# A change to a kernel

A Trainium2 kernel in raw Bass. Each change is traced through the code before it is run; then its result is given, and at the end why.

## The inputs

From the reference program:

~~~python
D_MODEL = 1024
BATCH = 1
SEQ = 512
DEPTH = 2
DEC_BATCH = 1
DEC_SEQ = 32
PAST_LEN = 1024
CHUNK = 64
Q_BLOCK = 128
N_MEM = 256
EPS = 1e-6
NEG_BIG = -1e30
EXP_CLIP = 80.0
FOX_HEADS = 8
FOX_DIM = 64
FOX_BIAS_INIT = 2.0
MLA_HEADS = 4
MLA_Q_RANK = 384
MLA_KV_RANK = 256
MLA_NOPE = 128
MLA_ROPE = 64
MLA_V = 128
ROPE_THETA = 10000.0
HG_HEADS = 4
HG_DK = 128
HG_DV = 128
X_HEADS = 4
X_DIM = 128
D_FF = 4 * D_MODEL
N_BRANCH = 3
BRANCH_W = 512
IN_SIZES = (FOX_HEADS * FOX_DIM, FOX_HEADS * FOX_DIM, FOX_HEADS * FOX_DIM, FOX_HEADS,
            MLA_Q_RANK, MLA_KV_RANK, MLA_ROPE,
            HG_HEADS * HG_DK, HG_HEADS * HG_DK, HG_HEADS * HG_DV, HG_HEADS * HG_DV,
            D_MODEL, D_MODEL, D_MODEL)
D_IN = sum(IN_SIZES)
kernel_name = 'hybrid_streaming_encoder_step'
~~~

The reference program's inputs, by name, type and shape:

~~~text
x_prompt: float32 [1, 512, 1024]
x_sample: float32 [1, 32, 1024]
cache_fox_k: float32 [2, 1, 1024, 8, 64]
cache_fox_v: float32 [2, 1, 1024, 8, 64]
cache_fox_logf: float32 [2, 1, 1024, 8]
cache_mla_ckv: float32 [2, 1, 1024, 256]
cache_mla_kpe: float32 [2, 1, 1024, 64]
state_hgrn: float32 [2, 1, 4, 128, 128]
cache_mem_k: float32 [2, 1, 256, 4, 128]
cache_mem_v: float32 [2, 1, 256, 4, 128]
mem_prompt: float32 [1, 256, 1024]
w_in: float32 [2, 1024, 7368]
b_fox: float32 [2, 8]
g_mla_q: float32 [2, 384]
w_mla_uq: float32 [2, 384, 768]
g_mla_kv: float32 [2, 256]
w_mla_ukv: float32 [2, 256, 1024]
g_hgrn_out: float32 [2, 128]
lb_hgrn: float32 [2, 512]
w_branch: float32 [2, 3, 512, 1024]
w_out: float32 [2, 1024, 1024]
w_xq: float32 [2, 1024, 512]
w_mem_k: float32 [2, 1024, 512]
w_mem_v: float32 [2, 1024, 512]
w_xo: float32 [2, 512, 1024]
w_up: float32 [2, 1024, 4096]
w_down: float32 [2, 4096, 1024]
g_norm: float32 [2, 6, 1024]
~~~

## The kernel

This version passes the check below. Parts that the changes do not touch are left out, as marked.

~~~python
from contextlib import ExitStack
import numpy as np
import concourse.bass as bass
from concourse import mybir
F32 = mybir.dt.float32
F32R = mybir.dt.float32r
U8 = mybir.dt.uint8
ALU = mybir.AluOpType
ACT = mybir.ActivationFunctionType
AX = mybir.AxisListType
P = 128
D_MODEL, SEQ, DEPTH, DEC_SEQ, PAST_LEN = 1024, 512, 2, 32, 1024
CHUNK, N_MEM, EPS, NEG_BIG, EXP_CLIP = 64, 256, 1e-6, -1e30, 80.0
FOX_HEADS, FOX_DIM = 8, 64
MLA_HEADS, MLA_Q_RANK, MLA_KV_RANK, MLA_NOPE, MLA_ROPE, MLA_V = 4, 384, 256, 128, 64, 128
ROPE_THETA = 10000.0
HG_HEADS, HG_DIM = 4, 128
X_HEADS, X_DIM = 4, 128
D_FF = 4 * D_MODEL
NT = SEQ + DEC_SEQ
HALF = NT // 2
TB = SEQ // P
KT = D_MODEL // P
MT = MLA_KV_RANK // P
QT = MLA_Q_RANK // P
# ... lines 26 to 32 stand in the diff
C_CKV = C_CQ + MLA_Q_RANK
C_KPE = C_CKV + MLA_KV_RANK
C_HQ = C_KPE + MLA_ROPE
C_HF, C_HI, C_HG = C_HQ + 512, C_HQ + 1024, C_HQ + 1536
C_GATE = C_HQ + 2048
K_ID, K_ONES, K_CAUSAL, K_CHUNK, K_SAMPLE, K_ROT = 0, 128, 256, 384, 512, 544
K_COS, K_SIN, K_RESET, K_SEL = 672, 672 + NT, 672 + 2 * NT, 672 + 3 * NT
K_HEAD = K_SEL + 256
K_END = K_HEAD + FOX_HEADS
V_NORM, V_CQ, V_CKV, V_HG, V_LB, V_ROWS = 0, 48, 51, 53, 54, 62
LEVELS = [64, 32, 16, 8, 4, 2, 1]
NL = len(LEVELS) + 1
LOW_ROWS = 32
BIG, SMALL = 2.0 ** 60, 2.0 ** -60
assert PAST_LEN % CHUNK == 0 and DEC_SEQ <= CHUNK
class Turns:
    def __init__(self):
        self.fills, self.uses, self.of, self.layer = {}, {}, {}, None
    def add(self, bank, name, parts=1):
        name = (self.layer, name)
        assert name not in self.of, name
# ... lines 54 to 60 stand in the diff
    "kpe": (1, 0), "qpe": (1, 1), "rot": (1, 2), ("mla", -1): (1, 3), ("mla", 1): (1, 4), ("mlas", "S"): (1, 5),
    ("mlas", "PV"): (1, 6), ("mla", "feat"): (1, 7),
    "hi": (2, 0), "hi 2": (2, 1), "kd": (2, 6), "hg": (2, 7)}
HG_GATE, HG_GATE_AT = 2, (4, 6)
def memory_name(i):
    return ("memk", "memv")[i // 4], i % 4
def weight_slots():
    s = []
    def w_in(col, n, name):
        s.extend(("w_in", 0, KT, col + P * i, P, [(name, i)]) for i in range(n))
    def gates(b):
        w_in_gate = C_GATE + D_MODEL * b
        s.extend(("w_in", 0, KT, w_in_gate + P * m, P, [("gate", b, m)]) for m in range(KT))
    def branch(b):
        for j in range(KT // 2):
            s.append((f"w_branch{b}", 0, 4, 256 * j, 256, [("br", b, 2 * j), ("br", b, 2 * j + 1)]))
            for i in MEMORY_AT.get((b, j), ()):
                memory(i)
    def memory(i):
        kind = ("memk", "memv")[i // 4]
        s.append(("w_mem_" + kind[3], 0, KT, P * (i % 4), P, [(kind, i % 4)]))
    w_in(C_FQ, 4, "fq"), w_in(C_FK, 4, "fk"), w_in(C_FF, 1, "ff"), w_in(C_FV, 4, "fv")
    gates(0), branch(0)
# ... lines 84 to 88 left out
    for n in range(KT):
        s.append(("w_out", 0, KT, P * n, P, [("out", n)]))
        for i in MEMORY_AT.get(("out", n), ()):
# ... lines 92 to 98 left out
SLOTS = weight_slots()
SLOT_OF = {name: n for n, s in enumerate(SLOTS) for name in s[5]}
N_SLOTS = len(SLOTS)
THIRDS = {("fq", 2): "TO", ("xq", 2): "TO", ("up", 0, 2): "TO",
# ... lines 103 to 112 left out
END_BANKS = ("T", "O", "A0", "A1")
def prompt_units(heads):
    return [(qb, h) for qb in range(TB) for h in range(heads)]
def plan_layer(t, count, layer):
    t.layer = layer
    def gemm(*names):
        for n in names:
            if n in THIRDS:
                t.add(THIRDS[n][0], (n, 0)), t.add(THIRDS[n][1], (n, 1))
                continue
            t.add(f"G{count['g'] % 2}", n)
            count["g"] += 1
    def tr(name):
        t.add("TO"[count["t"] % 2], name)
        count["t"] += 1
    def stat(k):
        t.add("A0", ("stat", k, 0)), t.add("A1", ("stat", k, 1))
    def tokens(kind):
        for tb in range(TB + 1):
            tr((kind, "tok", tb))
# ... lines 133 to 135 left out
    def attention(kind, heads):
        n = TB * heads
        gate((kind, -1))
        for i in range(n + 3):
            if i < n:
                t.add(SCORE_BANKS[i % 3], (kind, "S", i))
            if 2 <= i <= n + 1:
                gemm((kind, "PT", i - 2))
            if i >= 3 and (i - 3) % heads == 0:
                t.add("O", (kind, "O", (i - 3) // heads), heads)
            if i in PREPARED[kind]:
                gemm(PREPARED[kind][i])
            gate((kind, i))
    def sample(kind, banks=("A0", "A1", "T"), batches=3):
        for b in banks:
            t.add(b, (kind, "S", b))
        gate((kind, "S"))
        for j in range(batches):
            tr((kind, "PT", j))
        t.add("A0", (kind, "PV"))
        gate((kind, "PV"))
    def to_features(kind):
        for f in range(4):
            tr((kind, "feat", f))
        gate((kind, "feat"))
    def branch(b, memory=False):
        for j in range(KT // 2):
# ... lines 163 to 169 stand in the diff
    gemm(*[("fq", n) for n in range(4)], *[("fk", n) for n in range(4)], ("ff", 0), *[("fv", n) for n in range(4)])
# ... lines 171 to 178 stand in the diff
            t.add(b, (("foxs", g), "S", b))
        gate((("foxs", g), "S"))
        if g == 0:
            gemm(*[("foxs", 1, "KT", j) for j in range(4)])
        for j in range(3):
            tr((("foxs", g), "PT", j))
        t.add("A0", (("foxs", g), "PV"))
        gate((("foxs", g), "PV"))
    to_features("fox")
    branch(0)
    gemm(*[("cq", n) for n in range(QT)])
    gemm(("ckv", 0))
    stat(1)
    gemm(*[("ckv", n) for n in range(1, MT)], ("kpe", 0))
    gate("kpe")
    stat(2)
    t.add("A0", ("rot", 0, 0)), t.add("A1", ("rot", 0, 1))
    gemm(*[("qn", h) for h in range(4)], ("qpe", 0), ("qpe", 1))
    gate("qpe")
    for j in (1, 2):
        t.add("A0", ("rot", j, 0)), t.add("A1", ("rot", j, 1))
    gate("rot")
    tokens("ckv")
# ... lines 202 to 207 left out
    t.add("A1", ("mlas", "o"))
# ... lines 209 to 212 left out
    tokens("hi")
    for h in range(HG_HEADS + 1):
        for lv in range(NL):
            if h < HG_HEADS:
                gemm(("hgA", h, lv))
            if h and lv == HG_STEP_U:
                t.add("A0", ("hg", "U", h - 1)), t.add("A1", ("hg", "Us", h - 1))
            if h and lv == HG_STEP_O:
                tr(("hg", "O", h - 1)), tr(("hg", "Os", h - 1))
            if h < HG_HEADS and lv in HG_GATE_AT:
                a = HG_GATE_AT.index(lv)
                t.add(("A0", "A1")[a], (("gate", 2, HG_GATE + h), a))
        if h < HG_HEADS:
            tr(("hg", "kdT", h)), tr(("hg", "kdTs", h))
# ... lines 227 to 231 left out
    for n in range(KT):
        gemm(("out", n), *[memory_name(i) for i in MEMORY_AT.get(("out", n), ())])
    for kind in ("memk", "memv"):
        for b in range(MB):
            tr((kind, "tok", b))
# ... lines 237 to 245 left out
    for g in range(MLP_GROUPS):
        gemm(*[("up", g, n) for n in range(KT)])
        if g == MLP_GROUPS - 1 and layer + 1 < DEPTH:
            tr(("vec",))
        gemm(*[("down", g, n) for n in range(KT)])
    stat(7)
def plan_program():
# ... lines 253 to 255 left out
    for j in range(2 * (TB + 1)):
        t.add(END_BANKS[j % 4], ("x", j))
    t.add("T", ("vec",))
# ... lines 259 to 261 left out
    for j in range(2 * (TB + 1)):
        t.add(END_BANKS[j % 4], ("y", j))
    return t
def hybrid_encoder(nc, A, O):
    with ExitStack() as ctx:
# ... lines 267 to 281 left out
        raw = sb("w_raw", [P, RAW, KT * P])
        w_hi, w_lo = sb("w_hi", [P, SPLIT, KT * P], F32R), sb("w_lo", [P, SPLIT, KT * P], F32R)
        cst = sb("constants", [P, K_END])
# ... lines 285 to 297 left out
        M = alternatives(
            4 * RW,
            [("U", [P, KT, NT], F32)],
            [("fk_s", [DEC_SEQ, 512], F32), ("fo_tok", [P, TB, 512], F32), ("ncums", [FOX_HEADS, CACHED], F32),
             ("ncum_parts", [P, SEQ], F32R)])
        m_area = sb("m_area", [P, RW])
        R = alternatives(
# ... lines 305 to 308 left out
            [("fvT", [P, 4, NT], F32)],
# ... lines 310 to 322 left out
        S = alternatives(
            None,
            [("x_tok", [P, TB, D_MODEL], F32), ("xs_tok", [DEC_SEQ, D_MODEL], F32), ("mask32", [P, NL, P], F32)],
            [("fq", [P, FOX_HEADS, NT], F32), ("fk", [P, 4, NT], F32), ("fv_tok", [P, TB, 512], F32),
             ("fv_s", [DEC_SEQ, 512], F32), ("fk_tok", [P, TB, 512], F32),
             ("foS", [P, 4, DEC_SEQ], F32), ("fq_new", [P, FOX_HEADS, DEC_SEQ], F32),
             ("flogT", [FOX_HEADS, NT], F32), ("flogf", [P, TB + 1, FOX_HEADS], F32), ("clogf", [P, CB, FOX_HEADS], F32)],
            [("ckv", [P, MT, NT], F32), ("wukv", [P, MT, 1024], F32),
             ("qn", [P, 4, NT], F32), ("qpe", [P, 2, NT], F32), ("kn", [P, 4, SEQ], F32),
# ... lines 332 to 361 left out
        ident, ones = cst[:, K_ID:K_ID + P], cst[:, K_ONES:K_ONES + P]
        COS, SIN = cst[:, K_COS:K_COS + NT], cst[:, K_SIN:K_SIN + NT]
        SEL = cst[0:FOX_HEADS, K_SEL:K_SEL + 256]
# ... lines 365 to 367 left out
        raw_arrived = [sem(f"raw_arrived_{r}") for r in range(RAW)]
        high_split, weights_split = sem("high_split"), sem("weights_split")
        vector_chain, scalar_chain = sem("vector_chain"), sem("scalar_chain")
# ... lines 371 to 390 left out
        ident_loaded, consts_loaded = sem("ident_loaded"), sem("consts_loaded")
# ... lines 392 to 413 left out
        def emptied(eng, name, l=None):
            bank, _, uses, _ = turn(name, l)
            eng.wait_ge(EMPTIED[bank], uses + 1)
# ... lines 417 to 431 left out
        def pieces(name):
            if name in THIRDS:
                return [((name, a), bank_of((name, a))[:, 0:HALF], slice(a * HALF, (a + 1) * HALF)) for a in range(2)]
            return [(name, g_tile(name), slice(0, NT))]
# ... lines 436 to 458 left out
        def source(l, matrix, row, kt, col, cols):
            if matrix.startswith("w_branch"):
                w = A["w_branch"][l:l + 1, int(matrix[-1])]
            else:
                w = A["w_in" if matrix == "kpe" else matrix][l:l + 1]
            w = w.rearrange("a r c -> (a r) c")
            return w[row:row + P * kt, col:col + cols].rearrange("(k p) c -> p k c", p=P)
        def load_slot(sp, l, s):
            matrix, row, kt, col, cols, _ = SLOTS[s]
            at = N_SLOTS * l + s
            r = at % RAW
            if at >= RAW:
                sp.wait_ge(weights_split, at - RAW + 1)
            dst = raw[:, r, :].rearrange("p (k c) -> p k c", k=kt)
            src = source(l, matrix, row, kt, col, cols)
            if matrix == "kpe":
                sp.dma_start(dst[:, :, 0:MLA_ROPE], src).then_inc(raw_arrived[r], 16)
                sp.dma_start(dst[:, :, MLA_ROPE:P], src).then_inc(raw_arrived[r], 16)
            else:
                sp.dma_start(dst, src).then_inc(raw_arrived[r], 16)
        def raw_value(at):
            twice = [N_SLOTS * l + SLOT_OF["kpe", 0] for l in range(DEPTH)]
            return 16 * (at // RAW + 1) + 16 * sum(k <= at and k % RAW == at % RAW for k in twice)
        def load(eng, dst, src, key):
            eng.dma_start(dst, src).then_inc(DMA[key], 16)
        def layer_of(name, l):
            return A[name][l:l + 1]
        def sp_vectors(sp, l):
            v = layer_of("g_norm", l).rearrange("a g (t p) -> (a g t) p", p=P)
            load(sp, vecs[V_NORM:V_CQ, :], v, "vecs")
            load(sp, vecs[V_CQ:V_CKV, :], layer_of("g_mla_q", l).rearrange("a (t p) -> (a t) p", p=P), "vecs")
            load(sp, vecs[V_CKV:V_HG, :], layer_of("g_mla_kv", l).rearrange("a (t p) -> (a t) p", p=P), "vecs")
            load(sp, vecs[V_HG:V_LB, :], layer_of("g_hgrn_out", l), "vecs")
            load(sp, vecs[V_LB:V_ROWS, :], A["lb_hgrn"].rearrange("l (t p) -> (l t) p", p=P), "vecs")
        def sp_columns(sp, l):
            load(sp, bfox[:, :], layer_of("b_fox", l).rearrange("a h -> h a"), "columns")
            load(sp, lbsel[:, :], A["lb_select"][l:l + 1].rearrange("a p d -> (a p) d"), "columns")
# ... lines 496 to 502 stand in the diff
                        sp.wait_ge(x_ready, since(x_ready, 0))
                    else:
                        for j in range(2 * (TB + 1) - 4, 2 * (TB + 1)):
                            emptied(sp, ("x", j), l="in")
                    sp.dma_start(x_kept, x[:, :, :]).then_inc(DMA["x_out"], 16)
                if s == SLOT_OF["out", 4]:
                    emptied(sp, ("br", 2, KT - 1)), emptied(sp, ("br", 2, KT - 2))
                    sp.wait_ge(DMA["x_out"], since(DMA["x_out"], 16))
                    sp.dma_start(x[:, :, :], x_kept).then_inc(DMA["x_back"], 16)
                if l + 1 < DEPTH and s == SLOT_OF["up", 1, 0]:
                    sp_vectors(sp, l + 1), sp_columns(sp, l + 1)
        def split_slot(pool, l, s):
            at = N_SLOTS * l + s
            pool.wait_ge(raw_arrived[at % RAW], raw_value(at))
            if at >= SPLIT:
                filled(pool, last_piece(SLOTS[s - SPLIT][5][-1]), l=l - (s < SPLIT))
            nc.gpsimd.tensor_copy(w_hi[:, at % SPLIT, :], raw[:, at % RAW, :]).then_inc(high_split, 1)
            pool.wait_ge(high_split, at + 1)
            nc.gpsimd.tensor_tensor(w_lo[:, at % SPLIT, :], raw[:, at % RAW, :],
                                    w_hi[:, at % SPLIT, :].bitcast(F32), ALU.subtract).then_inc(weights_split, 1)
        def level_view(tile, lv):
            w = 2 * LEVELS[lv]
            return tile[:, 0:SEQ if w > DEC_SEQ else NT].rearrange("p (b w) -> p b w", w=w)
# ... lines 526 to 544 left out
        def pool_layer(pool, l):
            for s in range(N_SLOTS):
# ... lines 547 to 550 left out
        def slot_weights(pe, name):
            s = SLOT_OF[name]
            at = N_SLOTS * layer_now[0] + s
# ... lines 554 to 557 left out
            return [w[:, at % SPLIT, :].rearrange("p (k c) -> p k c", k=kt)[:, :, c:c + P] for w in (w_hi, w_lo)]
# ... lines 559 to 588 left out
        def norm_products(pe, k, names, hi, lo, base):
# ... lines 590 to 593 left out
            for t in range(KT):
                pe.wait_ge(h_lo_ready, since(h_lo_ready, base + t + 1))
                for name, G, (whi, wlo) in zip(names, banks, split):
                    for a in range(2):
                        c = slice(a * HALF, (a + 1) * HALF)
# ... lines 599 to 608 left out
        def half_product(pe, name, a, hi, lo):
            whi, wlo = slot_weights(pe, name)
            dst = bank_free(pe, (name, a))[:, 0:HALF]
            c = slice(a * HALF, (a + 1) * HALF)
# ... lines 613 to 638 left out
        def tokens(pe, kind, tiles):
            for tb in range(TB + 1):
                c0, c1 = (P * tb, P * tb + P) if tb < TB else (SEQ, NT)
                bank = bank_free(pe, (kind, "tok", tb))
                at = 0
                for tile in tiles:
                    rows = tile.shape[0]
                    last = pe.transpose(bank[0:c1 - c0, at:at + rows], tile[:, c0:c1], ident[0:rows, 0:rows])
                    at += rows
                last.then_inc(fill_sem((kind, "tok", tb)), 1)
# ... lines 649 to 654 left out
                    scores(pe, qb, h, dst).then_inc(fill_sem((kind, "S", i)), 1)
# ... lines 656 to 691 left out
        def memory_transposes(pe, j):
            if j == 0:
                pe.wait_ge(DMA["mem"], since(DMA["mem"], 16))
            transposes(pe, ("memT", j), [(S["mem_tok"][:, b, P * (2 * j + f):P * (2 * j + f) + P], 256 * f + P * b)
                                         for f in range(2) for b in range(MB)])
        def memory_products(pe, at):
            for i in MEMORY_AT.get(at, ()):
                if i == 0:
                    emptied(pe, ("memT", 3)), emptied(pe, ("memT", 2))
# ... lines 701 to 708 left out
                    for i in range(4):
                        memory_transposes(pe, i)
                memory_products(pe, (b, n // 2))
        def fox_cached_v(g):
            return R["fVc"] if g == 0 else S["fk_tok"][:, :, :].rearrange("p a (b c) -> p (a b) c", b=2)
        def chunks(name_banks):
            return list(zip(name_banks, (0, 512, 1024), (512, 1024, CACHED)))
        def pe_fox(pe):
            fq, fk = S["fq"], S["fk"]
            norm_products(pe, 0, (("fq", 0), ("fq", 1)), r_hi, r_lo, XG0)
            third_product(pe, ("fq", 2), r_hi, r_lo)
            gemm(pe, ("fq", 3), r_hi, r_lo)
            for n in range(4):
                gemm(pe, ("fk", n), r_hi, r_lo)
            gemm(pe, ("ff", 0), h_hi, h_lo, wait_h=H0)
            for n in range(4):
                gemm(pe, ("fv", n), h_hi, h_lo)
            emptied(pe, ("fk", 3))
            tokens(pe, "fk", [fk[:, n, :] for n in range(4)])
            pe.wait_ge(ff_vector, since(ff_vector, 2))
            for tb in range(TB + 1):
                c0, c1 = (P * tb, P * tb + P) if tb < TB else (SEQ, NT)
# ... lines 731 to 736 stand in the diff
                bank = bank_free(pe, name)
                for b in range(4):
# ... lines 739 to 746 stand in the diff
            def scores(pe, qb, h, dst):
                n = dst.shape[1]
                pe.matmul(dst, head_rows[:, h:h + 1].to_broadcast([P, P]), M["ncum_parts"][:, 0:n],
                          start=True, stop=True)
                return pe.matmul(dst, fq[:, h, P * qb:P * qb + P], fk[:, h // 2, 0:n],
                                 start=False, stop=True, skip_group_check=True)
            def cached_keys(name):
                _, g, _, j = name
                f, half = j // 2, j % 2
                if j == 0:
                    pe.wait_ge(DMA["foxc"], since(DMA["foxc"], 32 + 32 * g))
                transposes(pe, name, [(R["fKc"][:, 4 * half + b, P * f:P * f + P], P * b) for b in range(4)])
            attention(pe, "fox", scores, lambda b, h: S["fv_tok"][:, b, 64 * h:64 * h + 64], FOX_DIM, cached_keys)
            for g in range(2):
                kind = ("foxs", g)
                for j in (2, 3):
                    emptied(pe, ("foxs", g, "KT", j))
                for bank, c0, c1 in chunks(("A0", "A1", "T")):
                    dst = bank_free(pe, (kind, "S", bank))
                    pe.matmul(dst[:, 0:c1 - c0], SEL[:, P * g:P * g + P], M["ncums"][:, c0:c1],
                              start=True, stop=True)
                    for f in range(2):
                        k = R["fKT"][:, f, c0:c1] if c0 < PAST_LEN else fk[:, 2 * g + f, SEQ:NT]
                        q = S["fq_new"][:, :, :].rearrange("p h n -> p (h n)")
# ... lines 771 to 773 left out
                    last.then_inc(fill_sem((kind, "S", bank)), 1)
# ... lines 775 to 781 left out
                for f in range(2):
# ... lines 783 to 787 left out
                    last = pe.matmul(out, S["fv_s"][:, c:c + P], PTs[0:DEC_SEQ, CB, 64 * f:64 * f + 64],
# ... lines 789 to 793 left out
        def rot(pe, j, tile):
            for a in range(2):
                name = ("rot", j, a)
                pe.matmul(bank_free(pe, name)[:, 0:HALF], cst[:, K_ROT:K_ROT + P], tile[:, a * HALF:(a + 1) * HALF],
                          start=True, stop=True).then_inc(fill_sem(name), 1)
        def pe_mla(pe):
# ... lines 800 to 831 left out
            tokens(pe, "ckv", [ckv[:, 0, :], ckv[:, 1, :], kpe[0:MLA_ROPE, :]])
            pe.wait_ge(DMA["wukv"], since(DMA["wukv"], 16))
            for h in range(4):
                G = bank_free(pe, ("kn", h))
                for c in range(MT):
                    last = pe.matmul(G[:, 0, :], wukv[:, c, 256 * h:256 * h + P], ckv[:, c, 0:SEQ],
# ... lines 838 to 853 left out
            def latent(name):
# ... lines 855 to 864 left out
                else:
                    emptied(pe, ("mlas", "wukT", 0)), emptied(pe, ("mlas", "wukT", 1))
                    dst = one_bank(bank_free(pe, name))
                    for c in range(MT):
                        for h in range(4):
                            last = pe.matmul(dst[:, P * c + 32 * h:P * c + 32 * h + 32],
                                             R["wukT"][:, h, P * c:P * c + P], qn[:, h, SEQ:NT], start=True, stop=True)
# ... lines 872 to 874 left out
            for bank, c0, c1 in chunks(("A0", "A1", "T")):
                dst = bank_free(pe, ("mlas", "S", bank))
                old = c0 < PAST_LEN
                for c in range(MT):
                    k = R["ckvT"][:, c, c0:c1] if old else ckv[:, c, SEQ:NT]
                    pe.matmul(dst[:, 0:c1 - c0], R["qabs"][:, c, :], k, start=c == 0, stop=c == MT - 1)
                for j in range(4):
                    r = 64 * (j % 2)
                    k = R["kpeT"][r:r + 64, c0:c1] if old else kpe[r:r + 64, SEQ:NT]
                    last = pe.matmul(dst[32 * j:32 * j + 32, 0:c1 - c0], qpe[r:r + 64, j // 2, SEQ:NT], k,
# ... lines 885 to 906 left out
        def pe_hgrn(pe):
# ... lines 908 to 913 left out
            tokens(pe, "hi", [R["hviT"][:, n, :] for n in range(4)])
            emptied(pe, ("hi", "tok", TB)), emptied(pe, ("hi", "tok", TB - 1))
            def products(h, lv):
# ... lines 917 to 928 left out
                if diagonal or LEVELS[lv] < DEC_SEQ:
                    last = pe.matmul(G[0:DEC_SEQ, 1, 0:DEC_SEQ], k[:, SEQ:NT], q[:, SEQ:NT], start=True, stop=True)
# ... lines 931 to 941 left out
            def outputs(h):
# ... lines 943 to 958 left out
                pe.matmul(dst[0:DEC_SEQ, 0:P], R["hqd"][:, SEQ:NT], R["hS0"][:, h, :], start=False, stop=True) \
                    .then_inc(fill_sem(("hg", "Os", h)), 1)
            for h in range(HG_HEADS + 1):
# ... lines 962 to 970 left out
                if h < HG_HEADS:
# ... lines 972 to 974 left out
                    transposes(pe, ("hg", "kdTs", h), [(kd[:, SEQ:NT], 0)])
# ... lines 976 to 987 left out
        def pe_layer(pe):
# ... lines 989 to 1016 left out
            for j in range(4):
                last = pe.matmul(dst[32 * j:32 * j + 32, 0:N_MEM], xq[:, j, SEQ:NT], S["xsKT"][:, j, :],
# ... lines 1019 to 1043 left out
        def act_code():
# ... lines 1045 to 1111 left out
                            scale=SCALE[kind], accum_out=rsum[:, i:i + 1]).then_inc(empty_sem((kind, "S", i)), 1)
# ... lines 1113 to 1149 left out
            def o_high(act, kind):
                copy(r_hi[:, 0:4, SEQ:NT], O_S[kind][:, :, :]).then_inc(o_hi_ready, 1)
                for f in range(4):
                    name = (kind, "feat", f)
                    filled(act, name)
                    copy(r_hi[:, f, 0:SEQ], bank_of(name)).then_inc(o_hi_ready, 1)
            def memory_high(act, j):
                name = ("memT", j)
# ... lines 1158 to 1167 left out
            def memory_keep(act, at):
                for i in MEMORY_AT.get(at, ()):
# ... lines 1170 to 1195 left out
            def act_fox(act, l):
# ... lines 1197 to 1206 left out
                for m in range(4):
                    evacuate(act, ("fv", m), both(R["fvT"][:, m, :]))
# ... lines 1209 to 1212 left out
                emptied(act, ("fv", "tok", TB)), emptied(act, ("fv", "tok", TB - 1))
                store(act, "fox_v", l, S["fv_tok"][:, :, :], S["fv_s"][:, :], "v_out")
# ... lines 1215 to 1274 left out
            def act_hgrn(act, l):
# ... lines 1276 to 1340 left out
                for h in range(HG_HEADS):
                    for lv, half in enumerate(LEVELS):
                        i = h * len(LEVELS) + lv
                        n_tok = SEQ if 2 * half > DEC_SEQ else NT
# ... lines 1345 to 1358 left out
                        if lv == 5:
# ... lines 1360 to 1362 left out
                            lcp = hf[:, h, 0:SEQ].rearrange("p (b w) -> p b w", w=P)
# ... lines 1364 to 1379 left out
                load(act, S["mem_tok"][:, :, :], A["mem_prompt"][0].rearrange("(b p) c -> p b c", p=P), "mem")
# ... lines 1381 to 1438 left out
        def dve_code():
            n = [3]
            V = nc.vector
            def step(v, ins):
                n[0] += 1
                ins.then_inc(vector_chain, 1)
                v.wait_ge(vector_chain, n[0])
            def square_add(v, k, tiles, t):
                v.wait_ge(square_ready, since(square_ready, SQ0[k] + t + 1))
                first = tiles[:, 0, :] if t == 1 else acc
                ins = V.tensor_tensor(acc, first, tiles[:, t, :], ALU.add)
                if t < NORMS[k] - 1:
                    step(v, ins)
# ... lines 1452 to 1464 left out
            def post(v, k, gcol, tmp, *then):
                v.wait_ge(rs_ready, since(rs_ready, k + 1))
                for t in range(KT + 2):
# ... lines 1468 to 1471 left out
                    if 1 <= t <= KT:
                        v.wait_ge(vector_chain, n[0] - 1 if t < KT else n[0])
                        V.tensor_tensor(x[:, t - 1, :], x[:, t - 1, :], tmp[:, t - 1, :], ALU.add).then_inc(x_ready, 1)
                    if t >= 2 and then:
                        x_low(v, t - 2, *then)
            def to_tokens(v, kind, prompt, sample, cols):
                for tb in range(TB + 1):
                    name = (kind, "tok", tb)
                    filled(v, name)
                    dst = prompt[:, tb, 0:cols] if tb < TB else sample[:, 0:cols]
                    V.tensor_copy(dst, bank_of(name)[0:dst.shape[0], 0:cols]).then_inc(empty_sem(name), 1)
            def attention(v, kind, mask, dv):
                heads = HEADS[kind]
                units = prompt_units(heads)
                def outputs(qb):
# ... lines 1487 to 1491 left out
                    step(v, V.reciprocal(inv, rsum[:, qb * heads:(qb + 1) * heads]))
# ... lines 1493 to 1496 left out
                for i, (qb, h) in enumerate(units):
# ... lines 1498 to 1500 left out
                    if mask is not None:
                        diag = bank[:, nk - P:nk]
                        step(v, V.tensor_tensor(diag, diag, mask, ALU.add))
                    ins = V.tensor_reduce(negmax[:, i:i + 1], bank[:, 0:nk], AX.X, ALU.max, negate=True)
                    if SCALE[kind] != 1.0:
                        step(v, ins)
# ... lines 1507 to 1512 left out
            def sample(v, kind, n_keys, masked):
# ... lines 1514 to 1516 left out
                if masked:
                    new = SCORES[:, PAST_LEN:CACHED]
                    step(v, V.tensor_tensor(new, new, cst[:, K_SAMPLE:K_SAMPLE + DEC_SEQ], ALU.add))
                ins = V.tensor_reduce(negmax[:, 63:64], SCORES[:, 0:n_keys], AX.X, ALU.max, negate=True)
                if SCALE[kind] != 1.0:
                    step(v, ins)
# ... lines 1523 to 1526 left out
                step(v, V.tensor_reduce(rinv[:, 62:63], rsum[:, 60:60 + len(banks)], AX.X, ALU.add))
                step(v, V.reciprocal(rinv[:, 63:64], rinv[:, 62:63]))
                Ps = SBUF_P[kind][0]
                V.tensor_scalar_mul(Ps[:, 0:n_keys], Ps[:, 0:n_keys], rinv[:, 63:64]).then_inc(sample_probs, 1)
            def o_low(v, kind):
                v.wait_ge(o_hi_ready, since(o_hi_ready, OHI[kind] + 1))
                step(v, V.tensor_tensor(r_lo[:, 0:4, SEQ:NT], O_S[kind][:, :, :], r_hi[:, 0:4, SEQ:NT].bitcast(F32),
                                        ALU.subtract))
                for f in range(4):
                    name = (kind, "feat", f)
                    v.wait_ge(o_hi_ready, since(o_hi_ready, OHI[kind] + f + 2))
                    V.tensor_tensor(r_lo[:, f, 0:SEQ], bank_of(name), r_hi[:, f, 0:SEQ].bitcast(F32), ALU.subtract) \
                        .then_inc(empty_sem(name), 1)
            def memory_low(v, j):
                name = ("memT", j)
# ... lines 1542 to 1554 left out
            def merge(v, b):
                for m in range(KT):
# ... lines 1557 to 1561 left out
                    else:
                        step(v, V.tensor_tensor(both(g), g_tile(name), both(g), ALU.mult))
                        V.tensor_tensor(U[:, m, :], U[:, m, :], g, ALU.add).then_inc(empty_sem(name), 1)
# ... lines 1565 to 1574 left out
            def queries(v, m):
                for part, _, _ in pieces(("fq", m)):
                    filled(v, part)
                for part, src, c in pieces(("fq", m)):
                    for j in range(2):
                        r = slice(64 * j, 64 * j + 64)
                        ins = V.scalar_tensor_tensor(like(S["fq"][r, 2 * m + j, c], src), src[r], FOX_DIM ** -0.5,
# ... lines 1582 to 1597 left out
                        V.scalar_tensor_tensor(U[:, t, :], x[:, t, :], gT(V_NORM + t, V_NORM + t + 1), rs,
                                               ALU.mult, ALU.mult).then_inc(h32_ready, 1)
                    if t:
                        low(v, t - 1, H0, U)
            def lower_bound(v):
                v.wait_ge(DMA["columns"], since(DMA["columns"], 32))
                l0, l1 = gT(V_LB, V_LB + 4), gT(V_LB + 4, V_LB + 8)
                step(v, V.tensor_tensor(small[:, 16:20], l0, l1, ALU.max))
                step(v, V.tensor_tensor(small[:, 0:4], l0, small[:, 16:20], ALU.subtract))
                V.tensor_tensor(small[:, 4:8], l1, small[:, 16:20], ALU.subtract).then_inc(hz_vector, 1)
                v.wait_ge(hz_scalar, since(hz_scalar, 1))
                step(v, V.tensor_tensor(small[:, 16:20], small[:, 8:12], small[:, 12:16], ALU.add))
                step(v, V.reciprocal(small[:, 20:24], small[:, 16:20]))
                step(v, V.tensor_tensor(small[:, 8:12], small[:, 8:12], small[:, 20:24], ALU.mult))
                step(v, V.tensor_tensor(small[:, 12:16], small[:, 12:16], small[:, 20:24], ALU.mult))
                step(v, V.tensor_scalar(small[:, 16:20], small[:, 8:12], lbsel[:, 0:1], None, ALU.mult))
                step(v, V.scalar_tensor_tensor(small[:, 24:28], small[:, 12:16], lbsel[:, 1:2], small[:, 16:20],
                                               ALU.mult, ALU.add))
                step(v, V.tensor_scalar(small[:, 28:32], small[:, 24:28], -1.0, 1.0, ALU.mult, ALU.add))
            def dve_fox(v):
                e0, e1, flog = eg[0:FOX_HEADS, 0, :], eg[0:FOX_HEADS, 1, :], S["flogT"][:, :]
                step(v, V.memset(M["ncum_parts"][:, :].bitcast(F32), 0.0))
                emptied(v, ("ff", 0))
                V.scalar_tensor_tensor(e0, flog, -1.0, flog, ALU.mult, ALU.max).then_inc(ff_vector, 1)
                v.wait_ge(ff_scalar, since(ff_scalar, 1))
                V.scalar_tensor_tensor(flog, flog, 0.0, e1, ALU.min, ALU.subtract).then_inc(ff_vector, 1)
                to_tokens(v, "fk", S["fk_tok"], M["fk_s"], 512)
                for tb in range(TB + 1):
                    rows = P if tb < TB else DEC_SEQ
                    name = ("flogf", tb)
                    filled(v, name)
                    V.tensor_copy(S["flogf"][0:rows, tb, :], bank_of(name)[0:rows, 0:FOX_HEADS]) \
                        .then_inc(empty_sem(name), 1)
                v.wait_ge(ff_vector, since(ff_vector, 2))
                step(v, V.memset(e0, 1.0))
                parts, ncums = M["ncum_parts"], M["ncums"]
                step(v, V.tensor_tensor_scan(e1[:, 0:SEQ], e0[:, 0:SEQ], flog[:, 0:SEQ], 0.0, ALU.mult, ALU.subtract))
                high = parts[0:FOX_HEADS, :]
# ... lines 1636 to 1641 stand in the diff
                    init = 0.0 if j == 0 else ncums[:, 511:512]
                    V.tensor_tensor_scan(ncums[:, 512 * j:512 * j + 512], e0[:, 0:512], bank_of(name)[0:FOX_HEADS, :],
                                         init, ALU.mult, ALU.subtract).then_inc(empty_sem(name), 1)
                    emptied(v, name)
                V.tensor_tensor_scan(ncums[:, PAST_LEN:CACHED], e0[:, 0:DEC_SEQ], flog[:, SEQ:NT],
                                     ncums[:, PAST_LEN - 1:PAST_LEN], ALU.mult, ALU.subtract).then_inc(ncum_ready, 1)
                for j in range(2):
                    r = slice(64 - 64 * j, 128 - 64 * j)
# ... lines 1650 to 1656 stand in the diff
                for g in range(2):
                    sample(v, ("foxs", g), CACHED, True)
                    gate(v, (("foxs", g), "S")), gate(v, (("foxs", g), "PV"))
                o_low(v, "fox")
                gate(v, ("fox", "feat"))
                merge(v, 0)
            def rope(v, j, tile):
                t = eg[:, 0, :]
                for a in range(2):
                    name = ("rot", j, a)
                    c = slice(a * HALF, (a + 1) * HALF)
                    filled(v, name)
                    V.tensor_tensor(t[:, c], bank_of(name)[:, 0:HALF], SIN[:, c], ALU.mult).then_inc(empty_sem(name), 1)
                    emptied(v, name)
                step(v, V.tensor_tensor(tile, tile, COS, ALU.mult))
                V.tensor_tensor(tile, tile, t, ALU.add).then_inc(rope_ready, 1)
                v.wait_ge(rope_ready, since(rope_ready, j + 1))
            def dve_mla(v):
                cq, ckv = S["cq"], S["ckv"]
                for k, nt, tile, col in ((1, QT, cq, V_CQ), (2, MT, ckv, V_CKV)):
                    square_sum(v, k, S["msq"])
                    if k == 2:
                        gate(v, "kpe")
                    v.wait_ge(rs_ready, since(rs_ready, k + 1))
                    for t in range(nt):
                        ins = V.scalar_tensor_tensor(tile[:, t, :], tile[:, t, :], gT(col + t, col + t + 1), rs,
# ... lines 1683 to 1685 left out
                        else:
                            step(v, ins)
# ... lines 1688 to 1692 left out
                to_tokens(v, "ckv", S["mo_tok"], S["ckv_s"], 320)
                gate(v, ("mla", -1))
                attention(v, "mla", cst[:, K_CHUNK:K_CHUNK + P], MLA_V)
# ... lines 1696 to 1700 left out
            def dve_hgrn(v):
                hq, hf, hk, hg, hE = S["hq"], S["hf"], S["hk"], S["hg"], S["hE"]
                ta, tb_, tc, td, te = eg[:, 0, :], eg[:, 1, :], acc, rs, hE[:, 0, :]
                for h in range(HG_HEADS):
                    z = hf[:, h, :]
                    emptied(v, ("hf", h))
                    step(v, V.scalar_tensor_tensor(ta, z, -1.0, z, ALU.mult, ALU.max))
# ... lines 1708 to 1710 left out
                    step(v, V.tensor_scalar(tc, tc, lb, 1.0, ALU.mult, ALU.add))
                    step(v, V.tensor_scalar(td, tc, SMALL, 1.0, ALU.mult, ALU.max))
                    step(v, V.tensor_scalar_min(tc, tc, BIG))
                    V.scalar_tensor_tensor(te, z, 0.0, tb_, ALU.max, ALU.add).then_inc(hz_vector, 1)
# ... lines 1715 to 1717 left out
                    step(v, V.tensor_scalar(hk[:, h, :], hk[:, h, :], one_less, None, ALU.mult))
                    step(v, V.scalar_tensor_tensor(z, z, 0.0, tb_, ALU.min, ALU.subtract))
                    step(v, V.tensor_tensor(z, z, tc, ALU.add))
                    step(v, V.tensor_tensor(z, z, td, ALU.add))
                    V.tensor_tensor_scan(te, cst[:, K_RESET:K_RESET + NT], z, 0.0, ALU.mult, ALU.add) \
                        .then_inc(hz_vector, 1)
                    v.wait_ge(hz_vector, since(hz_vector, 4 + 3 * h))
                    step(v, V.tensor_copy(z, te))
# ... lines 1726 to 1755 left out
                def decay_differences(h):
# ... lines 1757 to 1759 left out
                    ends = lc[:, 0:SEQ].rearrange("p (b w) -> p b w", w=P)
                    V.tensor_tensor(kd[:, 0:SEQ].rearrange("p (b w) -> p b w", w=P), ends,
                                    ends[:, :, P - 1:P].to_broadcast([P, TB, P]), ALU.subtract)
                    V.tensor_scalar(kd[:, SEQ:NT], lc[:, SEQ:NT], lc[:, NT - 1:NT], None, ALU.subtract) \
# ... lines 1764 to 1768 left out
                def states(h):
# ... lines 1770 to 1772 left out
                    step(v, V.tensor_copy(ST[:, 0, :], bank[:, 0:P]))
                    for tb in range(1, TB - 1):
                        step(v, V.scalar_tensor_tensor(ST[:, tb, :], ST[:, tb - 1, :], small[:, 16 + tb:17 + tb],
                                                       bank[:, P * tb:P * tb + P], ALU.mult, ALU.add))
                    V.scalar_tensor_tensor(R["hSf"][:, h, :], ST[:, TB - 2, :], small[:, 15 + TB:16 + TB],
                                           bank[:, P * (TB - 1):P * TB], ALU.mult, ALU.add) \
                        .then_inc(empty_sem(name), 1)
                def new_state(h):
# ... lines 1781 to 1783 left out
                    V.scalar_tensor_tensor(R["hS0"][:, h, :], R["hS0"][:, h, :], small[:, 16 + TB:17 + TB],
                                           bank_of(name)[:, 0:P], ALU.mult, ALU.add).then_inc(empty_sem(name), 1)
                hg_difference(V, 0), hg_difference(V, 1)
                gate(v, "hi"), gate(v, "hi 2")
                to_tokens(v, "hi", S["hv"], S["hv_s"], 512)
# ... lines 1789 to 1851 left out
            def dve_mlp(v):
                v.wait_ge(DMA["out"], since(DMA["out"], 32))
                v.wait_ge(rs_ready, since(rs_ready, 7))
                for g in range(MLP_GROUPS):
# ... lines 1856 to 1872 left out
                    for m in range(KT):
# ... lines 1874 to 1877 left out
                        else:
                            emptied(v, ("down", g - 1, m))
                            V.tensor_tensor(both(U[:, m, :]), both(U[:, m, :]), g_tile(name), ALU.add) \
# ... lines 1881 to 1883 left out
                square_add(v, 7, S["sqx"], KT - 1)
                if layer_now[0] + 1 < DEPTH:
                    post(v, 7, V_NORM + 5 * KT, S["sqx"], H_PARTS + XG0, V_NORM, r_hi, r_lo, layer_now[0] + 1)
                else:
                    post(v, 7, V_NORM + 5 * KT, S["sqx"])
            def layer(v):
                v.wait_ge(rs_ready, since(rs_ready, 1))
                queries(v, 0), queries(v, 1)
                h_parts(v)
                keys_scaled(v, 2), keys_scaled(v, 3)
                lower_bound(v)
                dve_fox(v)
                dve_mla(v)
                dve_hgrn(v)
                dve_cross(v)
                dve_mlp(v)
            return layer, vectors, x_low
        def x_pieces():
            return [(tb, c) for tb in range(TB + 1) for c in range(2)]
        def block_tokens(tb):
            return (P * tb, P * tb + P) if tb < TB else (SEQ, NT)
        block = ctx.enter_context(nc.Block())
        @block.sync
# ... lines 1907 to 1913 stand in the diff
            sp.dma_start(S["mask32"][:, :, :], A["level_masks"]).then_inc(consts_loaded, 16)
            for l in range(DEPTH):
                layer_now[0] = l
                sp_layer(sp, l)
            layer_now[0] = "out"
            for tb in range(TB + 1):
                for c in range(2):
                    emptied(sp, ("y", (TB + 1) * c + tb))
                if tb < TB:
                    sp.dma_start(O["y_prompt"][0, P * tb:P * tb + P], R["y_tok"][:, tb, :]).then_inc(y_out, 16)
                else:
                    sp.dma_start(O["y_sample"][0], R["ys_tok"][:, :]).then_inc(y_out, 16)
            sp.wait_ge(y_out, 16 * (TB + 1))
        @block.gpsimd
        def _(pool):
            pool.wait_ge(zero_set, 1)
            for l in range(DEPTH):
                layer_now[0] = l
                pool_layer(pool, l)
        @block.tensor
        def _(pe):
            layer_now[0] = "in"
            pe.wait_ge(ident_loaded, 16)
            for j, (tb, c) in enumerate(x_pieces()):
                if c == 0:
                    pe.wait_ge(x_arrived[tb], 16)
                tok = S["x_tok"][:, tb, :] if tb < TB else S["xs_tok"][:, :]
                rows = tok.shape[0]
                bank = bank_free(pe, ("x", j))
                for f in range(4):
                    last = pe.transpose(bank[:, rows * f:rows * f + rows], tok[:, P * (4 * c + f):P * (4 * c + f) + P],
                                        ident[0:rows, 0:rows])
                last.then_inc(fill_sem(("x", j)), 1)
            vector_transposes(pe, 0)
            for l in range(DEPTH):
                layer_now[0] = l
                pe_layer(pe)
            for c in range(2):
                layer_now[0] = DEPTH - 1
                pe.wait_ge(x_ready, since(x_ready, 2 * KT + 4 * c + 4))
                layer_now[0] = "out"
                for tb in range(TB + 1):
                    c0, c1 = block_tokens(tb)
                    name = ("y", (TB + 1) * c + tb)
                    bank = bank_free(pe, name)
                    for f in range(4):
                        last = pe.transpose(bank[0:c1 - c0, P * f:P * f + P], x[:, 4 * c + f, c0:c1], ident)
# ... lines 1961 to 1966 stand in the diff
            act.dma_start(S["xs_tok"][:, :], A["x_sample"][0]).then_inc(x_arrived[TB], 16)
            layer_now[0] = "in"
            for j in range(2 * (TB + 1)):
                emptied(act, ("x", j))
            layer = act_code()
            for l in range(DEPTH):
                layer_now[0] = l
                layer(act, l)
            layer_now[0] = "out"
            for c in range(2):
                for tb in range(TB + 1):
                    name = ("y", (TB + 1) * c + tb)
                    filled(act, name)
                    dst = R["y_tok"][:, tb, 512 * c:512 * c + 512] if tb < TB else R["ys_tok"][:, 512 * c:512 * c + 512]
                    nc.scalar.copy(dst, bank_of(name)[0:dst.shape[0], :]).then_inc(empty_sem(name), 1)
        @block.vector
        def _(v):
            nc.vector.memset(eps[:, :], EPS).then_inc(vector_chain, 1)
            nc.vector.memset(zero[:, :], 0.0).then_inc(zero_set, 1)
            layer_now[0] = "in"
            for j, (tb, c) in enumerate(x_pieces()):
                filled(v, ("x", j))
                c0, c1 = block_tokens(tb)
# ... lines 1990 to 1999 left out
            nc.vector.tensor_copy(head_rows[:, :], cst[:, K_HEAD:K_HEAD + FOX_HEADS]).then_inc(vector_chain, 1)
# ... lines 2001 to 2007 left out
_OUTS = {
    "y_prompt": (1, SEQ, D_MODEL), "y_sample": (1, DEC_SEQ, D_MODEL),
    "p_fox_k": (DEPTH, 1, SEQ, FOX_HEADS, FOX_DIM), "p_fox_v": (DEPTH, 1, SEQ, FOX_HEADS, FOX_DIM),
    "p_fox_logf": (DEPTH, 1, SEQ, FOX_HEADS), "p_mla_ckv": (DEPTH, 1, SEQ, MLA_KV_RANK),
    "p_mla_kpe": (DEPTH, 1, SEQ, MLA_ROPE), "p_hgrn_state": (DEPTH, 1, HG_HEADS, HG_DIM, HG_DIM),
# ... lines 2013 to 2017 left out
def shape_constants():
# ... lines 2019 to 2022 left out
    c[:, K_CAUSAL:K_CAUSAL + P] = np.where(i[:, None] >= i[None, :], 0.0, NEG_BIG)
# ... lines 2024 to 2033 left out
    pos = np.concatenate([np.arange(SEQ), PAST_LEN + np.arange(DEC_SEQ)]).astype(np.float32)
# ... lines 2035 to 2051 left out
    return {"constants": c, "level_masks": masks, "lb_select": select}
def kernel(**inputs):
# ... lines 2054 to 2058 left out
    arrays, A, O = {}, {}, {}
    given = {n: _np.ascontiguousarray(inputs[n]) for n in _INS}
    given.update(shape_constants())
    for name, a in given.items():
        arrays[f"in_{name}"] = a
        A[name] = nc.dram_tensor(f"in_{name}", a.shape, _mybir.dt.from_np(a.dtype), kind="ExternalInput").ap()
    for name, shape in _OUTS.items():
        O[name] = nc.dram_tensor(f"out_{name}", shape, _mybir.dt.float32, kind="ExternalOutput").ap()
    hybrid_encoder(nc, A, O)
    r = _run(nc, [arrays], core_ids=[0])
    return tuple(r.results[0][f"out_{name}"] for name in _OUTS)
~~~

## The check

Each version is built for the chip and then run in the instruction-level simulator with its race detector on. The run must end, and the outputs must be finite and agree with the reference within bounds. A version can fail by a data race, a semaphore race, a deadlock, NaN or inf, wrong values, a read of memory that it has not written, or a refusal by the build. The simulator fills memory that was never written with NaN and refuses most reads of bytes that still belong to an earlier tile.

## Change 1, to the kernel above

~~~diff
--- before.py
+++ after.py
@@ -26,7 +26,7 @@
 MB = N_MEM // P
 CB = PAST_LEN // P
 CACHED = PAST_LEN + DEC_SEQ
-RAW, SPLIT = 4, 2
+RAW, SPLIT = 2, 3
 MLP_GROUPS = D_FF // D_MODEL
 C_FQ, C_FK, C_FV, C_FF = 0, 512, 1024, 1536
 C_CQ = C_FF + FOX_HEADS
@@ -54,7 +54,7 @@
         fills, uses = self.fills.get(bank, 0), self.uses.get(bank, 0)
         self.fills[bank], self.uses[bank] = fills + parts, uses + 1
         self.of[name] = (bank, fills, uses, parts)
-MEMORY_AT = {(2, 3): (0,), **{("out", n): (n + 1,) for n in range(6)}, ("out", 7): (7,)}
+MEMORY_AT = {(2, 3): (0,), **{("out", n): (n + 1,) for n in range(5)}, ("out", 7): (6, 7)}
 GATES = {
     ("fox", -1): (0, 0), ("fox", 1): (0, 1), ("fox", 3): (0, 2), (("foxs", 0), "S"): (0, 3), (("foxs", 0), "PV"): (0, 4),
     (("foxs", 1), "S"): (0, 5), (("foxs", 1), "PV"): (0, 6), ("fox", "feat"): (0, 7),
@@ -163,7 +163,7 @@
             gemm(("br", b, 2 * j), ("br", b, 2 * j + 1))
             if memory and j == 2:
                 for i in range(4):
-                    tr(("memT", i))
+                    t.add(END_BANKS[i], ("memT", i))
             for i in MEMORY_AT.get((b, j), ()):
                 gemm(memory_name(i))
     stat(0)
@@ -171,8 +171,8 @@
     tokens("fk")
     for tb in range(TB + 1):
         tr(("flogf", tb))
+    tokens("fv")
     tr(("clogf", 0)), tr(("clogf", 1))
-    tokens("fv")
     attention("fox", FOX_HEADS)
     for g in range(2):
         for b in ("A0", "A1", "T"):
@@ -496,7 +496,7 @@
             clog = layer_of("cache_fox_logf", l)[:, 0].rearrange("a s h -> (a s) h")
             load(sp, S["clogf"][:, :, :], clog.rearrange("(b p) h -> p b h", p=P), "clogf")
         def sp_layer(sp, l):
-            for s in range(0 if l else SPLIT, N_SLOTS):
+            for s in range(0 if l else 2, N_SLOTS):
                 load_slot(sp, l, s)
                 if s == SLOT_OF["fk", 0]:
                     if l:
@@ -731,6 +731,8 @@
                 name = ("flogf", tb)
                 pe.matmul(bank_free(pe, name)[0:c1 - c0, 0:FOX_HEADS], S["flogT"][:, c0:c1],
                           ident[0:FOX_HEADS, 0:FOX_HEADS], start=True, stop=True).then_inc(fill_sem(name), 1)
+            emptied(pe, ("fv", 3))
+            tokens(pe, "fv", [R["fvT"][:, n, :] for n in range(4)])
             pe.wait_ge(DMA["clogf"], since(DMA["clogf"], 16))
             for j in range(2):
                 name = ("clogf", j)
@@ -739,8 +741,6 @@
                     last = pe.matmul(bank[0:FOX_HEADS, P * b:P * b + P], S["clogf"][:, 4 * j + b, :], ident,
                                      start=True, stop=True)
                 last.then_inc(fill_sem(name), 1)
-            emptied(pe, ("fv", 3))
-            tokens(pe, "fv", [R["fvT"][:, n, :] for n in range(4)])
             gate_product(pe, ("fox", -1))
             pe.wait_ge(ncum_ready, since(ncum_ready, 1))
             emptied(pe, ("fv", "tok", TB))
@@ -1636,6 +1636,7 @@
                 step(v, V.tensor_copy(high, e1[:, 0:SEQ]))
                 step(v, V.tensor_tensor(parts[LOW_ROWS:LOW_ROWS + FOX_HEADS, :], e1[:, 0:SEQ], high.bitcast(F32),
                                         ALU.subtract))
+                to_tokens(v, "fv", S["fv_tok"], S["fv_s"], 512)
                 for j in range(2):
                     name = ("clogf", j)
                     filled(v, name)
@@ -1650,7 +1651,6 @@
                     step(v, V.memset(S["fq"][r, :, :].rearrange("p (m t) n -> p m t n", t=2)[:, :, j, :], 0.0))
                 emptied(v, ("fq", 3)), emptied(v, (("fq", 2), 1))
                 step(v, V.tensor_copy(S["fq_new"][:, :, :], S["fq"][:, :, SEQ:NT]))
-                to_tokens(v, "fv", S["fv_tok"], S["fv_s"], 512)
                 v.wait_ge(DMA["x_out"], since(DMA["x_out"], 16))
                 gate(v, ("fox", -1))
                 attention(v, "fox", cst[:, K_CAUSAL:K_CAUSAL + P], FOX_DIM)
@@ -1907,7 +1907,6 @@
         def _(sp):
             layer_now[0] = 0
             sp_vectors(sp, 0)
-            sp.dma_start(cst[:, 0:K_CAUSAL], A["constants"][:, 0:K_CAUSAL]).then_inc(ident_loaded, 16)
             load_slot(sp, 0, 0), load_slot(sp, 0, 1)
             sp_columns(sp, 0)
             sp.dma_start(cst[:, K_CAUSAL:K_END], A["constants"][:, K_CAUSAL:K_END]).then_inc(consts_loaded, 16)
@@ -1961,6 +1960,7 @@
                     last.then_inc(fill_sem(name), 1)
         @block.scalar
         def _(act):
+            act.dma_start(cst[:, 0:K_CAUSAL], A["constants"][:, 0:K_CAUSAL]).then_inc(ident_loaded, 16)
             act.preload_act_table_set("natural_log_exp_and_others")
             for tb in range(TB):
                 act.dma_start(S["x_tok"][:, tb, :], A["x_prompt"][0, P * tb:P * tb + P]).then_inc(x_arrived[tb], 16)
~~~

### Trace

1. Hunks in order.
 - `RAW, SPLIT = 2, 3` resizes `raw`, `w_hi`, `w_lo` and every `at % RAW`, `at % SPLIT`.
 - `MEMORY_AT` moves product 6 from ("out", 5) to ("out", 7).
 - `memT` turns go to T, O, A0, A1 instead of alternating T/O.
 - The plan puts `tokens("fv")` before `clogf`.
 - `sp_layer` starts at literal 2.
 - PE and Vector move the fv token work before `clogf`.
 - The `ident_loaded` DMA moves from SP to Activation.

2. Space. One slot is KT*P*4 = 4096 bytes per partition. Old: raw 16384, hi and lo 8192 each, 32768 in all. New: raw 8192, hi and lo 12288 each, 32768. No growth.

3. Raw ring. Slots 0 and 1 load without a wait, and `range(0 if l else 2, ...)` resumes at 2. Slot 2 waits `weights_split` ≥ 2-2+1 = 1, which is slot 0's low part finished; slot 3 waits 2. That subtraction follows the high copy through `high_split`, so both reads of raw are over. `raw_value(2)` = 16*(1+1) = 32 and raw_arrived[0] holds 16+16. After `kpe` the doubled increment is counted by `k % RAW == at % RAW`, generic in RAW. Can a later load fill a count early? Load at+2 on one semaphore needs split at, which comes after the wait. It cannot.

4. Split ring. Slots 0, 1, 2 need no release; slot 3 waits for slot 0's last piece. At layer 1, s=0, 1, 2 use SLOTS[-3], [-2], [-1] with `l - 1`, exactly three back. `slot_weights` indexes `at % SPLIT`. PE matmuls complete in program order, so the last piece covers the whole slot. A middle case, s=50 of layer 0, waits for slot 47. Closed. Pool's other work lies in left-out lines and cannot be judged.

5. Does the shorter raw ring deadlock SP? At ("out", 4) SP loads, then waits for `("br", 2, KT-1)` and KT-2 to empty. All branch 2 slots precede `out` 0 and are already issued. At ("fk", 0) it waits on the x pieces or `x_ready`, which need no later slot. At ("up", 1, 0) the load now waits for slot at-2 split instead of at-4, so its following `sp_vectors` and `sp_columns` start no earlier relative to the work. No cycle.

6. `MEMORY_AT`. Slots, plan and `memory_products` all loop over the same dict. Products 0; 1 to 5; then 6, 7 cover eight once each. The last slots run out 7, memv 2, memv 3, matching `gemm(("out", n), *...)`. Closed.

7. memT banks. Each transpose set writes columns 256*f + P*b, up to 512 fp32, one 2 KiB bank; x pieces already fill A0 and A1 this way. The count of four taken from T/O leaves parity alone. `bank_free` orders A0/A1 after their previous turn.
 Question: `emptied(pe, ("memT", 3)), emptied(pe, ("memT", 2))` formerly named both banks' last turns, now only A1 and A0. Are parts 0 and 1 covered? The producer is `memory_low(v, j)`, whose body is partly left out; by its sibling `o_low`, Vector releases after Activation's high copy. The Trainium skill's page on PSUM gives VectorE a strict FIFO queue. The kernel leans on later increments elsewhere: in `decay_differences` the first `kd` write carries none, and the following `tensor_scalar` signals both. Low 0 and 1 precede low 3 on Vector if called in order, and each waited for its high part. This stands on that order.

8. fv tokens. t turns: fk 0-4, flogf 5-9, fv 10-14, clogf 15-16, starting even: clogf moves from T, O to O, T. clogf 0 on O waits for fv token 3 to empty, clogf 1 on T for token 4. Vector runs `to_tokens(v, "fv", ...)` before the clogf loop, so both empty first. PE's token transposes need `emptied(pe, ("fv", 3))`, from Activation's evacuation, which needs no clogf in the printed lines. PE, Vector and plan agree. `fv_tok` starts at 17408+8704 = 26112 bytes in S, beyond `mask32` (20480 to 24576), and the tokens wait for PE's fills. `V.wait` on x_out followed this copy before and still does. `step` counts are untouched.

9. Identity DMA. Activation issues it once, 16 to `ident_loaded`; PE waits 16. Same destination, queue legal for a plain copy. Closed.

10. Weighing: no fault follows from printed lines. The riskiest access is memory product 0 reading the parts from memT 0 and 1, closed by Vector order behind `emptied(pe, ("memT", 3))`. The remaining doubt is Pool work that might lean on the old split distance. A pass is forecast.

Verdict before the run: it passes the check (chance of passing: 80 in 100).

### Result

The version failed with a data race.

~~~text
RaceCondition: Single-core race (core 0)
READ(fq) without proper synchronization with prior op WRITE(fq) which is DVE instruction #89, but this READ is only synchronized with DVE instructions through #88.
Prior Instruction I-24771 : DVE Memset out=[dt.float32@fq_set+278528:[[4352, 64], [1088, 4], [1, 544]]] mode=Const constant=0  update:S[vector_chain]++1
Current Instruction I-3322 :  PE Matmult out=[dt.float32@psum_set+2048:[[4096, 128], [1, 128]]] in=[dt.float32@fk_set:[[2176, 128], [1, 128]], dt.float32@fq_set:[[4352, 128], [1, 128]]] start_tensor_calc=False stop_tensor_calc=True tile_size=(128, 128) tile_position=(0, 0)  update:S[filled_A0]++1
~~~

## Trying a fix

The message says that a PE matmul filling A0 reads `fq` while synchronized only through DVE #88; the prior write is memset #89. Its offset 278528 is 64 * 4352, so it starts at partition 64: the j = 0 memset, directly after the scan that increments `ncum_ready`. PE waits for that scan and for `emptied(pe, ("fv", "tok", TB))`. The fv copies used to follow both memsets and the `fq_new` copy, so their releases covered these. Change 1 moved `to_tokens(v, "fv", ...)` before the clogf loop, and that cover went; step 8 missed it. The repair must give PE a signal behind both memsets. Placing `ncum_ready` on the `fq_new` copy covers the scan, both memsets, the two `fq` waits and the copy, and keeps the fv tokens early. No other printed reader seems left without cover.

~~~diff
--- before.py
+++ after.py
@@ -1646,10 +1646,11 @@
                     emptied(v, name)
                 V.tensor_tensor_scan(ncums[:, PAST_LEN:CACHED], e0[:, 0:DEC_SEQ], flog[:, SEQ:NT],
-                                     ncums[:, PAST_LEN - 1:PAST_LEN], ALU.mult, ALU.subtract).then_inc(ncum_ready, 1)
+                                     ncums[:, PAST_LEN - 1:PAST_LEN], ALU.mult, ALU.subtract)
                 for j in range(2):
                     r = slice(64 - 64 * j, 128 - 64 * j)
                     step(v, V.memset(S["fq"][r, :, :].rearrange("p (m t) n -> p m t n", t=2)[:, :, j, :], 0.0))
                 emptied(v, ("fq", 3)), emptied(v, (("fq", 2), 1))
-                step(v, V.tensor_copy(S["fq_new"][:, :, :], S["fq"][:, :, SEQ:NT]))
+                V.tensor_copy(S["fq_new"][:, :, :], S["fq"][:, :, SEQ:NT]).then_inc(ncum_ready, 1)
+                v.wait_ge(ncum_ready, since(ncum_ready, 1))
                 v.wait_ge(DMA["x_out"], since(DMA["x_out"], 16))
                 gate(v, ("fox", -1))
~~~

PE already waits for `ncum_ready` before the attention, and the single increment per layer now follows the scan and both memsets. Vector still waits for its own copy. `n[0]` and the `vector_chain` increments both drop by one, so they agree. A left-out waiter on `ncum_ready` would wait longer and could close a cycle only ahead of the `fq` evacuations, which is unlikely. The larger risk is a second race that this one hid, in the new rings or in the `memT` banks. Chance of passing: 77 in 100.

The patched version passed the check.

The run confirms that `ncum_ready` behind the memsets removes the race and that no second fault shows; the patched version was not run on a chip. It cures the fault: PE's existing wait now follows completed writes, and the fv tokens stay early. Given up is the chance for PE to see the scan finished before the memsets and the `fq_new` copy. A separate semaphore on that copy, waited on by PE before `attention`, would also serve. The sample scores' read of `fq_new` also lost that fv release. Later score-bank releases likely order it in change 1, though the waits between Vector and Activation are in left-out lines, and in the patched version `ncum_ready` covers it.

## Why change 1 failed

The rule is that a wait on a compute instruction's increment covers the compute instructions that stood before it on the signalling engine, not the DMAs that engine issued, and nothing after it. The score product contracts all 128 partitions, while `queries` fills one 64-partition half per head, so the zeros in the other half must have landed. Before the change each `step` waited for its memset, and the fv token release came later. The Trainium skill's overview page states that engines run in parallel and synchronize only through semaphores, so a chip could feed stale halves into scores (not run).

The trace in hindsight. Step 8 went wrong. It followed the moved `to_tokens(v, "fv", ...)` forward, checking banks, `fv_tok` bytes and the plan, but never asked what its old place gave PE. It remarked only that the x_out wait still follows. The removed line stood directly after the `fq_new` copy and the memsets, and PE's `emptied(pe, ("fv", "tok", TB))` is printed in `pe_fox` ahead of the Fox attention. Listing what that wait covered, before and after, would have shown the loss.

The same step also took the T/O turn count as starting even, which no printed line shows for both layers. Step 7 rested on the order of the low parts, whose code is partly left out; the patched version keeps those `memT` banks and passes. Step 10 named the wrong riskiest access, and its statement that no fault follows from printed lines was false: the memsets, the moved call and PE's two waits are all printed. The counts in steps 2, 3 and 4 hold.

To carry over. When a signalling block moves earlier on its engine, list every write, read and wait that stood before it in the old order and is now after it, then check whether each consumer of the signal relied on it for those as well and has no other wait that covers them.
